# gMLP, gated delta rule, memory cross-attention, output projection, residual and norm

A Trainium2 kernel in Tile, and a series of changes to it. Each change is traced through the code, then its result is given.

The kernel normalises 1024 token rows in two halves of 512, transposes them, and keeps each half on chip as an F32R high part and an F32R remainder (ahi, alo). proj streams weight pieces through the rings wraw, whi and wlo and accumulates three products per k tile into one PSUM bank; smaller steps are queued on the list later and issued after the next projection's matmuls. Each half computes a gMLP branch, cross-attention over 256 memory rows whose keys and values pass through the DRAM tile kv_d, and eight delta-rule heads with their state in st, and stores the mixed columns in mix_d. A last pass multiplies mix_d by w_out, adds x, and applies the final norm. Tile dependencies and the slot counts of each tag order the engines and the DMA queues.

## The inputs

The reference program's inputs, by name, type and shape:

~~~text
x: float32 [1, 1024, 2048]
mem: float32 [1, 256, 2048]
ln_g: float32 [1, 2048]
w_in: float32 [1, 2048, 6672]
gmlp_ln_g: float32 [1, 512]
gmlp_ln_b: float32 [1, 512]
gmlp_ws: float32 [1, 4, 128, 128]
gmlp_bs: float32 [1, 4, 128]
conv_w: float32 [1, 4, 3072]
dn_a_log: float32 [1, 8]
dn_dt_bias: float32 [1, 8]
dn_norm_g: float32 [1, 128]
mem_norm_g: float32 [1, 2048]
w_mem_kv: float32 [1, 2048, 1024]
w_out: float32 [1, 2048, 2048]
final_g: float32 [2048]
~~~

## The kernel

This version passes the check below.

~~~python
import math
from contextlib import ExitStack
import concourse.bass as bass
import concourse.tile as tile
from concourse import mybir
from concourse.masks import make_identity
from concourse._compat import with_exitstack
F32 = mybir.dt.float32
F32R = mybir.dt.float32r
AF = mybir.ActivationFunctionType
ALU = mybir.AluOpType
AX = mybir.AxisListType
PSUM = bass.MemoryType.PSUM
DRAM = bass.MemoryType.DRAM
P = 128
D = 2048
KT = D // P
NQ = 4
SEQ = 1024
HT = 512
NT = HT // P
NMEM = 256
GW, DW, XW = 512, 1024, 512
NG, NH, NX = 4, 8, 4
EPS = 1e-6
C_U, C_V, C_Z = 0, GW, 2 * GW
C_Q = 3 * GW
C_K = C_Q + DW
C_DV = C_K + DW
C_DZ = C_DV + DW
C_AB = C_DZ + DW
C_CQ = C_AB + 2 * NH
C_CZ = C_CQ + XW
KP = 4
NEG = -1.0e30
GELU_C = math.sqrt(2.0 / math.pi)
@with_exitstack
def kernel_body(
    ctx: ExitStack,
    tc: tile.TileContext,
    x: bass.AP,
    mem: bass.AP,
    ln_g: bass.AP,
    w_in: bass.AP,
    gmlp_ln_g: bass.AP,
    gmlp_ln_b: bass.AP,
    gmlp_ws: bass.AP,
    gmlp_bs: bass.AP,
    conv_w: bass.AP,
    dn_a_log: bass.AP,
    dn_dt_bias: bass.AP,
    dn_norm_g: bass.AP,
    mem_norm_g: bass.AP,
    w_mem_kv: bass.AP,
    w_out: bass.AP,
    final_g: bass.AP,
    out: bass.AP,
):
    nc = tc.nc
    x, mem, w_in, out = x[0], mem[0], w_in[0], out[0]
    w_mem_kv, w_out, conv_w = w_mem_kv[0], w_out[0], conv_w[0]
    cst = ctx.enter_context(tc.tile_pool(name="cst", bufs=1))
    act = ctx.enter_context(tc.tile_pool(name="act", bufs=1))
    wp = ctx.enter_context(tc.tile_pool(name="wp", bufs=1))
    dr = ctx.enter_context(tc.tile_pool(name="dr", bufs=1, space=DRAM))
    uid = [0]
    def T(pool, shape, tag, bufs, dt=F32):
        uid[0] += 1
        return pool.tile(list(shape), dt, name=f"{tag}_{uid[0]}", tag=tag, bufs=bufs)
    def C(shape, name):
        return cst.tile(list(shape), F32, name=name, tag=name)
    def bc(ap, n):
        return ap.unsqueeze(ap.ndim).to_broadcast(list(ap.shape) + [n])
    def rep(ap, n):
        return ap.unsqueeze(1).to_broadcast([ap.shape[0], n, ap.shape[1]])
    V, S, G, PE = nc.vector, nc.scalar, nc.gpsimd, nc.tensor
    pp = ctx.enter_context(tc.tile_pool(name="pp", bufs=1))
    ps = ctx.enter_context(tc.tile_pool(name="ps", bufs=1, space=PSUM))
    def acc():
        return T(ps, [P, HT], "acc", 2)
    def tpb():
        return T(ps, [P, HT], "tp", 2)
    def dnb():
        return T(ps, [P, HT], "dn", 4)
    def load_rows(src, tag):
        xh = [T(pp, [P, 2, HT], tag, 2) for _ in range(2)]
        for c2 in range(2):
            nc.sync.dma_start(
                xh[c2], src[:, c2 * 2 * HT : (c2 + 1) * 2 * HT].rearrange("p (c n) -> p c n", n=HT)
            )
        return xh
    mem_rows = [load_rows(mem[0:P], "inv")]
    rows = C([P, P], "rows")
    nc.sync.dma_start(rows[0:96], conv_w.rearrange("k (c p) -> (k c) p", p=P))
    nc.sync.dma_start(rows[96:112], ln_g[0].rearrange("(c p) -> c p", p=P))
    nc.sync.dma_start(rows[112:128], mem_norm_g[0].rearrange("(c p) -> c p", p=P))
    mem_rows.append(load_rows(mem[P : 2 * P], "gt2"))
    ident = C([P, P], "ident")
    make_identity(nc, ident)
    ones = C([P, P], "ones")
    G.memset(ones, 1.0)
    utri = C([P, P], "utri")
    G.affine_select(out=utri, in_=ones, compare_op=ALU.is_ge, fill=0.0, base=0,
                    pattern=[[1, P]], channel_multiplier=-1)
    mneg = C([P, P], "mneg")
    G.memset(mneg, 0.0)
    G.affine_select(out=mneg, in_=mneg, compare_op=ALU.is_ge, fill=NEG, base=0,
                    pattern=[[1, P]], channel_multiplier=-1)
    mhalf = C([P, 32], "mhalf")
    G.memset(mhalf, -0.5)
    def rsqrt_to(o, a):
        G.tensor_tensor(out=o, in0=a, in1=mhalf[:, : a.shape[1]], op=ALU.pow)
    rows2 = C([9, P], "rows2")
    nc.sync.dma_start(rows2[0:4], gmlp_ln_g[0].rearrange("(c p) -> c p", p=P))
    nc.sync.dma_start(rows2[4:8], gmlp_ln_b[0].rearrange("(c p) -> c p", p=P))
    nc.sync.dma_start(rows2[8:9], dn_norm_g)
    dtb = C([P, NH], "dtb")
    nc.sync.dma_start(dtb, dn_dt_bias[0].partition_broadcast(P))
    nal = C([P, NH], "nal")
    nc.sync.dma_start(nal, dn_a_log[0].partition_broadcast(P))
    S.activation(nal, nal, AF.Exp)
    V.tensor_scalar(nal, nal, -1.0, None, op0=ALU.mult)
    pt = tpb()
    PE.transpose(pt[:, 0:P], rows, ident)
    PE.transpose(pt[:, P : P + 9], rows2, ident[0:9, 0:9])
    cw = C([P, 96], "cw")
    V.tensor_scalar(cw, pt[:, 0:96], 0.5, None, op0=ALU.mult)
    gcol = C([P, 32], "gcol")
    V.tensor_copy(gcol, pt[:, 96:128])
    col2 = C([P, 9], "col2")
    V.tensor_scalar(col2[:, 0:8], pt[:, P : P + 8], 0.25, None, op0=ALU.mult)
    V.tensor_scalar(col2[:, 8:9], pt[:, P + 8 : P + 9], 0.5, None, op0=ALU.mult)
    abf = T(pp, [P, KT, 16], "E", 2)
    nc.sync.dma_start(abf, w_in[:, C_AB : C_AB + 16].rearrange("(k p) c -> p k c", p=P))
    abw = cst.tile([P, KT * 32 + 96], F32R, name="abw", tag="abw")
    V.tensor_scalar(abw[:, KT * 32 :], ident[:, 0:96], 0.0, None, op0=ALU.mult)
    abv = abw[:, 0 : KT * 32].rearrange("p (k c) -> p k c", c=32)
    S.copy(abv[:, :, 0:16], abf)
    V.tensor_tensor(out=abv[:, :, 16:32], in0=abf, in1=abv[:, :, 0:16], op=ALU.subtract)
    halo = C([P, 24, 3], "halo")
    V.memset(halo, 0.0)
    st = [C([P, P], f"st{h}") for h in range(NH)]
    for h in range(NH):
        V.memset(st[h], 0.0)
    mix_d = [dr.tile([KT, P, HT], F32, name=f"mixd{h}", tag=f"mixd{h}") for h in range(2)]
    hT_d = dr.tile([KT, P, HT], F32, name="hTd", tag="hTd")
    later = []
    def split_to(hi, lo, src, eng=None):
        S.copy(hi, src)
        (eng or G).tensor_tensor(out=lo, in0=src, in1=hi, op=ALU.subtract)
    def w_piece(src, eng=None, rawtag=None):
        raw = T(pp, src.shape, *rawtag) if rawtag else T(wp, src.shape, "wraw", 4)
        nc.sync.dma_start(raw, src)
        hi = T(wp, src.shape, "whi", 5, F32R)
        lo = T(wp, src.shape, "wlo", 5, F32R)
        split_to(hi, lo, raw, eng)
        return hi, lo
    def proj(w, c0, rhs, engs=(None,)):
        n = rhs(0)[0].shape[-1]
        a = acc()
        todo = later[:]
        later.clear()
        for kp in range(KT // KP):
            hi, lo = w_piece(
                w[kp * KP * P : (kp + 1) * KP * P, c0 : c0 + P].rearrange("(k p) c -> p k c", p=P),
                engs[kp % len(engs)],
            )
            for kk in range(KP):
                k = kp * KP + kk
                rh, rl = rhs(k)
                PE.matmul(a[:, :n], hi[:, kk], rh, start=k == 0, stop=False)
                PE.matmul(a[:, :n], hi[:, kk], rl, start=False, stop=False)
                PE.matmul(a[:, :n], lo[:, kk], rh, start=False, stop=k == KT - 1)
        for fn in todo:
            fn()
        return a
    def flush():
        while later:
            later.pop(0)()
    def norm_rows(xh):
        xt = [xh[c // 2][:, c % 2] for c in range(4)]
        ss = T(pp, [P, 4], "ss", 4)
        for c in range(4):
            jk = T(pp, [P, HT], "jk", 1)
            S.activation(jk, xt[c], AF.Square, accum_out=ss[:, c : c + 1])
        r = T(pp, [P, 2], "rr", 4)
        V.tensor_reduce(r[:, 0:1], ss, axis=AX.X, op=ALU.add)
        V.tensor_scalar(r[:, 0:1], r[:, 0:1], 1.0 / D, EPS, op0=ALU.mult, op1=ALU.add)
        rsqrt_to(r[:, 1:2], r[:, 0:1])
        for c in range(4):
            V.tensor_scalar(xt[c], xt[c], r[:, 1:2], None, op0=ALU.mult)
        return xt
    def spread(xt, g0, put):
        for q in range(NQ):
            tp = tpb()
            for k in range(4):
                PE.transpose(tp[:, k * P : (k + 1) * P], xt[q][:, k * P : (k + 1) * P], ident)
            hg = T(pp, [P, 4, P], "tn", 3)
            V.tensor_tensor(
                out=hg, in0=tp.rearrange("p (k t) -> p k t", t=P),
                in1=bc(gcol[:, g0 + 4 * q : g0 + 4 * q + 4], P), op=ALU.mult,
            )
            put(q, hg)
    def act_quads(n=HT):
        his = [T(act, [P, 4, HT], "ahi", 4, F32R) for _ in range(NQ)]
        los = [T(act, [P, 4, HT], "alo", 4, F32R) for _ in range(NQ)]
        return his, los
    mhi, mlo = [], []
    for i in range(KT // 2):
        mhi.append(T(pp, [P, 2, NMEM], ("kT", "qT")[i % 2], 4, F32R))
        mlo.append(T(pp, [P, 2, NMEM], ("vs", "kd")[i % 2], 4, F32R))
    def mrhs(k):
        return mhi[k // 2][:, k % 2], mlo[k // 2][:, k % 2]
    for mt in range(2):
        xt = norm_rows(mem_rows[mt])
        def put_mem(q, hg, mt=mt):
            for k in range(2):
                sl = slice(mt * P, (mt + 1) * P)
                split_to(mhi[2 * q + k][:, :, sl], mlo[2 * q + k][:, :, sl], hg[:, 2 * k : 2 * k + 2], (V, G)[k])
        spread(xt, 16, put_mem)
    his0, los0 = act_quads()
    def prep0(tt):
        xt = norm_rows(load_rows(x[tt * P : (tt + 1) * P], ("ut2", "inv", "gt2", "ut2")[tt]))
        def put(q, hg):
            sl = slice(tt * P, (tt + 1) * P)
            split_to(his0[q][:, :, sl], los0[q][:, :, sl], hg, (V, G)[q % 2])
        spread(xt, 0, put)
    kv_d = dr.tile([2, NX, P, 2, NMEM], F32, name="kvd", tag="kvd")
    for h in range(NX):
        a = proj(w_mem_kv, h * P, mrhs, (None, V))
        t = T(pp, [P, 2, NMEM], "zg", 4, F32R)
        split_to(t[:, 0], t[:, 1], a[:, :NMEM], V)
        nc.sync.dma_start(kv_d[0, h], t.bitcast(F32))
        if h % 2 == 0:
            prep0(h // 2)
    for h in range(NX):
        a = proj(w_mem_kv, XW + h * P, mrhs, (None, V))
        vt = T(pp, [P, NMEM], "E", 2)
        S.copy(vt, a[:, :NMEM])
        def turn(h=h, vt=vt):
            tp = dnb()
            for mt in range(2):
                PE.transpose(tp[:, mt * P : (mt + 1) * P], vt[:, mt * P : (mt + 1) * P], ident)
            t = T(pp, [P, 2, NMEM], "zg", 4, F32R)
            split_to(t[:, 0], t[:, 1], tp[:, :NMEM], V)
            nc.sync.dma_start(kv_d[1, h], t.bitcast(F32))
        later.append(turn)
        if h % 2 == 0:
            prep0(2 + h // 2)
    wsT = [C([P, P], f"wsT{g}") for g in range(NG)]
    bt = [C([P, P], f"bt{g}") for g in range(NG)]
    def gmlp_consts():
        bsb = T(pp, [P, NG * P], "E", 2)
        nc.sync.dma_start(bsb, gmlp_bs[0].rearrange("g t -> (g t)").partition_broadcast(P))
        V.tensor_scalar(bsb, bsb, 0.25, None, op0=ALU.mult)
        wt = T(pp, [P, NG, P], "E", 2)
        nc.sync.dma_start(wt, gmlp_ws[0].rearrange("g t s -> t g s"))
        tp = dnb()
        for g in range(NG):
            PE.transpose(tp[:, g * P : (g + 1) * P], wt[:, g], ident)
        for g in range(NG):
            V.tensor_tensor(out=wsT[g], in0=tp[:, g * P : (g + 1) * P], in1=utri, op=ALU.mult)
        tp = dnb()
        for g in range(NG):
            sl = slice(g * P, (g + 1) * P)
            PE.matmul(tp[:, sl], ones, wsT[g], start=True, stop=True)
            V.scalar_tensor_tensor(bt[g], tp[:, sl], col2[:, 4 + g : 5 + g], bsb[:, sl], op0=ALU.mult, op1=ALU.add)
    later.append(gmlp_consts)
    def prep1(tt):
        xt = norm_rows(load_rows(x[HT + tt * P : HT + (tt + 1) * P], ("inv", "gt2")[tt % 2]))
        def put(q, hg):
            nc.sync.dma_start(
                hT_d[4 * q : 4 * q + 4, :, tt * P : (tt + 1) * P].rearrange("k p n -> p k n"), hg
            )
        spread(xt, 0, put)
    RTAGS = (
        (("kT", 4, 1), ("qT", 4, 1)) * 2
        + (("E", 2, 1), ("E", 2, 1), ("gt2", 2, 2), ("E", 2, 1), ("E", 2, 1), ("inv", 2, 2), ("inv", 2, 2), ("gt2", 2, 2)),
        (("gt2", 2, 2), ("inv", 2, 2), ("ut2", 2, 2), ("gt2", 2, 2), ("inv", 2, 2), ("ut2", 2, 2)) * 2,
    )
    def reload(src, tags):
        his, los = act_quads()
        k, i = 0, 0
        while k < KT:
            tag, bufs, n = tags[i]
            raw = T(pp, [P, n, HT], tag, bufs)
            nc.sync.dma_start(raw, src[k : k + n].rearrange("k p n -> p k n"))
            for kk in range(n):
                split_to(his[k // 4][:, k % 4], los[k // 4][:, k % 4], raw[:, kk], (V, G)[k % 2])
                k += 1
            i += 1
        return his, los
    def half(hf, his, los):
        def rhs(k):
            return his[k // 4][:, k % 4], los[k // 4][:, k % 4]
        def project(c0):
            return proj(w_in, c0, rhs)
        def store_mix(k, t):
            nc.sync.dma_start(mix_d[hf][k], t)
        def tanh_gate(a, o):
            t = T(pp, [P, HT], "tn", 3)
            S.activation(t, a, AF.Tanh, scale=0.5)
            V.scalar_tensor_tensor(o, t, 1.0, a, op0=ALU.add, op1=ALU.mult)
        def to_tokens(src):
            tp = tpb()
            for tt in range(NT):
                PE.transpose(tp[:, tt * P : (tt + 1) * P], src[:, tt * P : (tt + 1) * P], ident)
            return tp.rearrange("p (t c) -> p t c", c=P)
        def gelu2(a, o):
            S.copy(o, a)
            t = T(pp, [P, HT], "tn", 3)
            S.activation(t, o, AF.Square)
            V.tensor_scalar(t, t, 0.044715 * GELU_C, GELU_C, op0=ALU.mult, op1=ALU.add)
            V.tensor_tensor(out=t, in0=t, in1=o, op=ALU.mult)
            S.activation(t, t, AF.Tanh)
            V.scalar_tensor_tensor(o, t, 1.0, o, op0=ALU.add, op1=ALU.mult)
        vk = [T(pp, [P, GW], tag, 4) for tag in ("ai", "ai", "kd", "kd")]
        for g in range(NG):
            a = project(C_V + g * P)
            gv = T(pp, [P, HT], "vs", 4)
            gelu2(a, gv)
            def turn(g=g, gv=gv):
                tp = to_tokens(gv)
                for tt in range(NT):
                    S.copy(vk[tt][:, g * P : (g + 1) * P], tp[:, tt])
            later.append(turn)
            if hf == 0:
                later.append(lambda g=g: prep1(g))
        def layer_norm():
            for tt in range(NT):
                bst = T(pp, [P, 6], "bst", 2)
                V.bn_stats(bst, vk[tt])
                mvr = T(pp, [P, 3], "mvr", 2)
                V.bn_aggr(mvr[:, 0:2], bst)
                V.tensor_scalar(mvr[:, 1:2], mvr[:, 1:2], 4.0 * EPS, None, op0=ALU.add)
                rsqrt_to(mvr[:, 2:3], mvr[:, 1:2])
                V.tensor_scalar(vk[tt], vk[tt], mvr[:, 0:1], mvr[:, 2:3], op0=ALU.subtract, op1=ALU.mult)
        later.append(layer_norm)
        for g in range(NG):
            u = T(pp, [P, HT], "qT", 4)
            gelu2(project(C_U + g * P), u)
            z = T(pp, [P, HT], "kT", 4)
            tanh_gate(project(C_Z + g * P), z)
            V.tensor_tensor(out=z, in0=z, in1=u, op=ALU.mult)
            def gate(g=g, u=u, z=z):
                d = tpb()
                for tt in range(NT):
                    PE.matmul(d[:, tt * P : (tt + 1) * P], vk[tt][:, g * P : (g + 1) * P], wsT[g],
                              start=True, stop=True)
                V.scalar_tensor_tensor(u.rearrange("p (t c) -> p t c", c=P), d.rearrange("p (t c) -> p t c", c=P),
                                       col2[:, g : g + 1], rep(bt[g], NT), op0=ALU.mult, op1=ALU.add)
                V.tensor_tensor(out=u, in0=u, in1=z, op=ALU.mult)
                store_mix(g, u)
            later.append(gate)
        sm = 1.0 / math.sqrt(P)
        mkT, mv = [], []
        for i in range(NX // 2):
            for j, (tag, to) in enumerate((("gt2", mkT), ("ut2", mv))):
                t = T(pp, [P, 2, 2, NMEM], tag, 2, F32R)
                nc.gpsimd.dma_start(t, kv_d[j, 2 * i : 2 * i + 2].rearrange("h p s m -> p h s m"))
                to += [t[:, 0], t[:, 1]]
        for h in range(NX):
            cq = [T(pp, [P, HT], "kT", 4, F32R) for _ in range(2)]
            split_to(*cq, project(C_CQ + h * P), V)
            pT = [[T(pp, [P, HT], tag, 4, F32R) for tag in ("vs", "kd")] for _ in range(2)]
            def scores(h=h, cq=cq, pT=pT):
                for t2 in range(2):
                    d = tpb()
                    for j in range(2):
                        tt = 2 * t2 + j
                        sl = slice(tt * P, (tt + 1) * P)
                        dj = d[:, j * NMEM : (j + 1) * NMEM]
                        PE.matmul(dj, cq[0][:, sl], mkT[h][:, 0], start=True, stop=False)
                        PE.matmul(dj, cq[0][:, sl], mkT[h][:, 1], start=False, stop=False)
                        PE.matmul(dj, cq[1][:, sl], mkT[h][:, 0], start=False, stop=True)
                    dv = d.rearrange("p (j m) -> p j m", m=NMEM)
                    mx = T(pp, [P, 4], "mx", 4)
                    V.tensor_reduce(mx[:, 0:2], dv, axis=AX.X, op=ALU.max)
                    V.tensor_scalar(mx[:, 0:2], mx[:, 0:2], -sm, None, op0=ALU.mult)
                    pr = T(pp, [P, 2, NMEM], "E", 2)
                    for j in range(2):
                        S.activation(pr[:, j], dv[:, j], AF.Exp, bias=mx[:, j : j + 1], scale=sm,
                                     accum_out=mx[:, 2 + j : 3 + j])
                    V.reciprocal(mx[:, 2:4], mx[:, 2:4])
                    V.tensor_tensor(out=pr, in0=pr, in1=bc(mx[:, 2:4], NMEM), op=ALU.mult)
                    tp = tpb()
                    for m in range(2):
                        for j in range(2):
                            PE.transpose(tp[:, (2 * m + j) * P : (2 * m + j + 1) * P],
                                         pr[:, j, m * P : (m + 1) * P], ident)
                    for m in range(2):
                        sl = slice(t2 * 2 * P, (t2 + 1) * 2 * P)
                        split_to(pT[m][0][:, sl], pT[m][1][:, sl], tp[:, 2 * m * P : (2 * m + 2) * P], V)
            later.append(scores)
            z = T(pp, [P, HT], "qT", 4)
            tanh_gate(project(C_CZ + h * P), z)
            def mixin(h=h, pT=pT, z=z):
                d = tpb()
                for m in range(2):
                    PE.matmul(d, mv[h][:, 0, m * P : (m + 1) * P], pT[m][0], start=m == 0, stop=False)
                    PE.matmul(d, mv[h][:, 0, m * P : (m + 1) * P], pT[m][1], start=False, stop=False)
                    PE.matmul(d, mv[h][:, 1, m * P : (m + 1) * P], pT[m][0], start=False, stop=m == 1)
                V.scalar_tensor_tensor(z, d, 0.5, z, op0=ALU.mult, op1=ALU.mult)
                store_mix(NG + NH + h, z)
            later.append(mixin)
        NU = NT * NH
        a = acc()
        for k in range(KT):
            rh, rl = rhs(k)
            wk = abw[:, k * 32 : k * 32 + P]
            PE.matmul(a, wk, rh, start=k == 0, stop=False)
            PE.matmul(a, wk, rl, start=False, stop=k == KT - 1)
        ab = T(pp, [32, HT], "tn", 3)
        S.copy(ab, a[0:32])
        sc = T(pp, [P, 12, NT, NH], "sc", 1)
        beta, gg, gc, egl, edk, ngb = (sc[:, i] for i in range(6))
        w0, w1, w2, w3, w4, egc = (sc[:, i] for i in range(6, 12))
        gc_d = dr.tile([NT, NH, P], F32, name=f"gcd{hf}", tag=f"gcd{hf}")
        def decays():
            tp = tpb()
            for tt in range(NT):
                PE.transpose(tp[:, tt * 32 : tt * 32 + 32], ab[:, tt * P : (tt + 1) * P], ident[0:32, 0:32])
            abt = T(pp, [P, NT, 2 * NH], "abt", 1)
            tpv = tp[:, 0 : NT * 32].rearrange("p (t c) -> p t c", c=32)
            S.copy(abt, tpv[:, :, 0 : 2 * NH])
            V.tensor_tensor(out=abt, in0=abt, in1=tpv[:, :, 2 * NH :], op=ALU.add)
            S.activation(beta, abt[:, :, NH:], AF.Tanh, scale=0.5)
            V.tensor_scalar(beta, beta, 1.0, 0.5, op0=ALU.add, op1=ALU.mult)
            V.tensor_tensor(out=w0, in0=abt[:, :, 0:NH], in1=rep(dtb, NT), op=ALU.add)
            S.activation(w1, w0, AF.Abs)
            S.activation(w1, w1, AF.Exp, scale=-1.0)
            V.tensor_scalar(w2, w1, 2.0, None, op0=ALU.add)
            V.reciprocal(w2, w2)
            V.tensor_tensor(out=w2, in0=w1, in1=w2, op=ALU.mult)
            V.tensor_tensor(out=w3, in0=w2, in1=w2, op=ALU.mult)
            V.tensor_scalar(w4, w3, 1.0 / 15.0, None, op0=ALU.mult)
            for c in (13.0, 11.0, 9.0, 7.0, 5.0, 3.0):
                V.scalar_tensor_tensor(w4, w4, 1.0 / c, w3, op0=ALU.add, op1=ALU.mult)
            V.scalar_tensor_tensor(w4, w4, 1.0, w2, op0=ALU.add, op1=ALU.mult)
            V.tensor_scalar(w0, w0, 0.0, None, op0=ALU.max)
            V.scalar_tensor_tensor(w0, w4, 2.0, w0, op0=ALU.mult, op1=ALU.add)
            V.tensor_tensor(out=gg, in0=w0, in1=rep(nal, NT), op=ALU.mult)
            dp = dnb()
            ggf = gg.rearrange("p t h -> p (t h)")
            PE.matmul(dp[:, 0:NU], utri, ggf, start=True, stop=True)
            PE.matmul(dp[:, NU : 2 * NU], ones, ggf, start=True, stop=True)
            gcf = gc.rearrange("p t h -> p (t h)")
            V.tensor_copy(gcf, dp[:, 0:NU])
            S.activation(egl.rearrange("p t h -> p (t h)"), dp[:, NU : 2 * NU], AF.Exp)
            V.tensor_tensor(out=edk.rearrange("p t h -> p (t h)"), in0=dp[:, NU : 2 * NU], in1=gcf, op=ALU.subtract)
            S.activation(edk, edk, AF.Exp)
            S.activation(egc, gc, AF.Exp)
            V.tensor_scalar(ngb, egc, -1.0, None, op0=ALU.mult)
            tp = tpb()
            PE.transpose(tp[0:NU, 0:P], gcf, ident)
            gr = T(pp, [NU, P], "gr", 1)
            V.tensor_copy(gr, tp[0:NU, 0:P])
            nc.sync.dma_start(gc_d.rearrange("t h p -> (t h) p"), gr)
        later.append(decays)
        def conv(which, h, o):
            ct = which * NH + h
            a = project((C_Q, C_K, C_DV)[which] + h * P)
            xr = T(pp, [P, HT + 3], "xr", 2)
            V.tensor_copy(xr[:, 0:3], halo[:, ct])
            S.copy(xr[:, 3:], a)
            V.tensor_copy(halo[:, ct], xr[:, HT : HT + 3])
            w = [cw[:, k * 24 + ct : k * 24 + ct + 1] for k in range(4)]
            V.tensor_scalar(o, xr[:, 0:HT], w[0], None, op0=ALU.mult)
            for k in range(1, 4):
                V.scalar_tensor_tensor(o, xr[:, k : k + HT], w[k], o, op0=ALU.mult, op1=ALU.add)
            t = T(pp, [P, HT], "tn", 3)
            S.activation(t, o, AF.Tanh)
            V.scalar_tensor_tensor(o, t, 1.0, o, op0=ALU.add, op1=ALU.mult)
        def sumsq(o, src):
            for tt in range(NT):
                jk = T(pp, [P, P], "jq", 1)
                S.activation(jk, src[:, tt], AF.Square, accum_out=o[:, tt : tt + 1])
        def qk(h, q, k, hs, gt):
            qt = to_tokens(q)
            sumsq(hs[:, 0], qt)
            kt = to_tokens(k)
            sumsq(hs[:, 1], kt)
            kd = T(pp, [P, NT, P], "kd", 4)
            V.tensor_tensor(out=kd, in0=kt, in1=bc(edk[:, :, h], P), op=ALU.mult)
            V.tensor_scalar(hs[:, 0:2], hs[:, 0:2], EPS, None, op0=ALU.add)
            V.reciprocal(hs[:, 3], hs[:, 1])
            V.tensor_tensor(out=hs[:, 3], in0=hs[:, 3], in1=beta[:, :, h], op=ALU.mult)
            V.tensor_scalar(hs[:, 2], hs[:, 3], -1.0, None, op0=ALU.mult)
            rsqrt_to(hs[:, 4], hs[:, 1])
            V.tensor_tensor(out=hs[:, 4], in0=hs[:, 4], in1=hs[:, 1], op=ALU.mult)
            e = T(pp, [P, NT, P], "E", 2)
            nc.sync.dma_start(e, gc_d[:, h].partition_broadcast(P))
            eg = T(pp, [P, NT, P], "tn", 3)
            S.activation(eg, e, AF.Exp)
            for tt in range(NT):
                V.scalar_tensor_tensor(e[:, tt], e[:, tt], gc[:, tt, h : h + 1], mneg,
                                       op0=ALU.subtract, op1=ALU.min)
            S.activation(e, e, AF.Exp)
            ch = T(pp, [P, NT, 2, P], "inv", 2, F32R)
            cl = T(pp, [P, NT, 2, P], "inv", 2, F32R)
            for i, src in enumerate((k, q)):
                split_to(ch[:, :, i], cl[:, :, i], src.rearrange("p (t c) -> p t c", c=P))
            ai = T(pp, [P, NT, P], "ai", 4)
            for t2 in range(NT // 2):
                d = dnb()
                for j in range(2):
                    tt = 2 * t2 + j
                    dd = d[:, j * 2 * P : (j + 1) * 2 * P]
                    PE.matmul(dd, ch[:, tt, 0], ch[:, tt], start=True, stop=False)
                    PE.matmul(dd, ch[:, tt, 0], cl[:, tt], start=False, stop=False)
                    PE.matmul(dd, cl[:, tt, 0], ch[:, tt], start=False, stop=True)
                dv = d.rearrange("p (t s c) -> p t s c", s=2, c=P)
                for j in range(2):
                    tt = 2 * t2 + j
                    V.scalar_tensor_tensor(gt[:, tt], dv[:, j, 0], hs[:, 2, tt : tt + 1], e[:, tt],
                                           op0=ALU.mult, op1=ALU.mult)
                ts = slice(2 * t2, 2 * t2 + 2)
                V.tensor_tensor(out=ai[:, ts], in0=dv[:, :, 1], in1=e[:, ts], op=ALU.mult)
            V.tensor_tensor(out=q, in0=q, in1=eg.rearrange("p t c -> p (t c)"), op=ALU.mult)
            return kd, ai
        def inverse(gt):
            gd = T(pp, [32, 32, 32], "inv", 2)
            gv = gt.rearrange("p h t i -> p (h t) i")
            gdr = T(dr, [32, 32, 32], "gdr", 2)
            for b in range(4):
                sl = slice(b * 32, (b + 1) * 32)
                nc.sync.dma_start(gdr[b * 8 : (b + 1) * 8].rearrange("c j i -> j c i"), gv[sl, :, sl])
            nc.sync.dma_start(gd, gdr)
            ti = T(pp, [32, 32, 32], "inv", 2)
            tmp = T(pp, [32, 256], "tn", 3)
            G.memset(ti, 0.0)
            G.affine_select(out=ti, in_=ti, compare_op=ALU.not_equal, fill=1.0, base=0,
                            pattern=[[1, 32], [-1, 32]], channel_multiplier=0)
            for j in range(31):
                n, m = 31 - j, j + 1
                tv = tmp[:, 0 : n * m].rearrange("p (n m) -> p n m", m=m)
                V.tensor_tensor(out=tv, in0=bc(gd[:, j, j + 1 :], m), in1=rep(ti[:, j, 0:m], n), op=ALU.mult)
                V.tensor_tensor(out=ti[:, j + 1 :, 0:m], in0=ti[:, j + 1 :, 0:m], in1=tv, op=ALU.add)
            V.tensor_copy(gd.rearrange("p i m -> p m i"), ti)
            tdr = T(dr, [32, 32, 32], "tdr", 2)
            nc.sync.dma_start(tdr, ti)
            udr = T(dr, [32, 32, 32], "udr", 2)
            nc.sync.dma_start(udr, gd)
            return tdr, udr
        def levels(gt, tdr, udr):
            NB = 2 * NT
            g = gt.rearrange("p h t i -> p (h t) i")
            t = T(pp, [P, NB, 64], "tT", 1)
            ut = T(pp, [P, 2, NT, P], "ut2", 2)
            u = ut.rearrange("p h t i -> p (h t) i")
            G.memset(t[0:64], 0.0)
            G.memset(u, 0.0)
            for b in range(4):
                sl = slice(b * 32, (b + 1) * 32)
                if b < 3:
                    c0 = 32 * (b % 2)
                    nc.sync.dma_start(t[sl, :, c0 : c0 + 32], tdr[b * 8 : (b + 1) * 8].rearrange("c i j -> i c j"))
                nc.sync.dma_start(u[sl, :, sl], udr[b * 8 : (b + 1) * 8].rearrange("c i j -> i c j"))
            y = T(pp, [P, NB, 32], "yT", 1)
            d = dnb()
            d32 = d[:, 0 : NB * 32].rearrange("p (c m) -> p c m", m=32)
            for c in range(NB):
                for b in (0, 64):
                    PE.matmul(d32[b + 32 : b + 64, c], g[b : b + 32, c, b + 32 : b + 64], t[b : b + 32, c, 0:32],
                              start=True, stop=True)
            for b in (0, 64):
                S.copy(y[b + 32 : b + 64], d32[b + 32 : b + 64])
            du = dnb()
            d32 = du[:, 0 : NB * 32].rearrange("p (c m) -> p c m", m=32)
            for c in range(NB):
                for b in (0, 64):
                    PE.matmul(d32[b : b + 32, c], y[b + 32 : b + 64, c], u[b + 32 : b + 64, c, b + 32 : b + 64],
                              start=True, stop=True)
                PE.matmul(d32[32:64, c], u[32:64, c, 32:64], y[32:64, c], start=True, stop=True)
            for b in (0, 64):
                V.tensor_copy(u[b : b + 32, :, b + 32 : b + 64], d32[b : b + 32])
            S.copy(t[32:64, :, 0:32], d32[32:64])
            y2 = T(pp, [P, NB, 64], "y2", 1)
            d = dnb()
            d64 = d.rearrange("p (c m) -> p c m", m=64)
            for c in range(NB):
                PE.matmul(d64[64:P, c], g[0:64, c, 64:P], t[0:64, c], start=True, stop=True)
            S.copy(y2[64:P], d64[64:P])
            d = dnb()
            d64 = d.rearrange("p (c m) -> p c m", m=64)
            for c in range(NB):
                PE.matmul(d64[0:64, c], y2[64:P, c], u[64:P, c, 64:P], start=True, stop=True)
            V.tensor_copy(u[0:64, :, 64:P], d64[0:64])
            return ut
        def v_rows(v, hs):
            vs = T(pp, [P, NT, P], "vs", 4)
            V.tensor_tensor(out=vs, in0=to_tokens(v), in1=bc(hs[:, 4], P), op=ALU.mult)
            return vs
        def scan(h, q, k, kd, hs, ai, u, vs):
            s = st[h]
            for tt in range(NT):
                sl = slice(tt * P, (tt + 1) * P)
                d = dnb()
                PE.matmul(d[:, 0:P], k[:, sl], s, start=True, stop=True)
                r3 = T(pp, [P, P], "r3", 2)
                V.scalar_tensor_tensor(r3, d[:, 0:P], ngb[:, tt, h : h + 1], vs[:, tt],
                                       op0=ALU.mult, op1=ALU.add)
                d = dnb()
                PE.matmul(d[:, 0:P], u[:, tt], r3, start=True, stop=True)
                w = T(pp, [P, P], "ww", 2)
                S.activation(w, d[:, 0:P], AF.Copy, scale=hs[:, 3, tt : tt + 1])
                d = dnb()
                PE.matmul(d[:, 0:P], q[:, sl], s, start=True, stop=False)
                PE.matmul(d[:, 0:P], ai[:, tt], w, start=False, stop=True)
                S.copy(vs[:, tt], d[:, 0:P])
                d2 = dnb()
                PE.matmul(d2[:, 0:P], kd[:, tt], w, start=True, stop=True)
                V.scalar_tensor_tensor(s, s, egl[:, tt, h : h + 1], d2[:, 0:P], op0=ALU.mult, op1=ALU.add)
        def heads_out(h, hs, ob, z):
            sumsq(hs[:, 5], ob)
            V.reciprocal(hs[:, 6], hs[:, 0])
            V.tensor_scalar(hs[:, 6], hs[:, 6], 1.0 / P, None, op0=ALU.mult)
            V.tensor_tensor(out=hs[:, 7], in0=hs[:, 6], in1=hs[:, 5], op=ALU.mult)
            V.tensor_scalar(hs[:, 7], hs[:, 7], 1.0 / P, EPS, op0=ALU.mult, op1=ALU.add)
            V.tensor_scalar(hs[:, 8], hs[:, 0], float(P), None, op0=ALU.mult)
            V.tensor_tensor(out=hs[:, 8], in0=hs[:, 7], in1=hs[:, 8], op=ALU.mult)
            rsqrt_to(hs[:, 9], hs[:, 8])
            V.tensor_tensor(out=ob, in0=ob, in1=bc(hs[:, 9], P), op=ALU.mult)
            tp = dnb()
            for tt in range(NT):
                PE.transpose(tp[:, tt * P : (tt + 1) * P], ob[:, tt], ident)
            V.scalar_tensor_tensor(z, tp, col2[:, 8:9], z, op0=ALU.mult, op1=ALU.mult)
            store_mix(NG + h, z)
        for p in range(NH // 2):
            hp = (2 * p, 2 * p + 1)
            gt = T(pp, [P, 2, NT, P], "gt2", 2)
            qs, ks, hss, rest = [], [], [], []
            vss = [None, None]
            for i, h in enumerate(hp):
                q = T(pp, [P, HT], "qT", 4)
                conv(0, h, q)
                k = T(pp, [P, HT], "kT", 4)
                conv(1, h, k)
                hs = T(pp, [P, 10, NT], "hs", 4)
                qs.append(q)
                ks.append(k)
                hss.append(hs)
                later.append(lambda h=h, q=q, k=k, hs=hs, i=i: rest.append(qk(h, q, k, hs, gt[:, i])))
            for i, h in enumerate(hp):
                v = T(pp, [P, HT], "tn", 3)
                conv(2, h, v)
                def v_later(i=i, v=v):
                    vss[i] = v_rows(v, hss[i])
                later.append(v_later)
            inv = inverse(gt)
            def gate(i):
                z = T(pp, [P, HT], "zg", 4)
                tanh_gate(project(C_DZ + hp[i] * P), z)
                return z
            zs = [gate(0)]
            ut = levels(gt, *inv)
            for i, h in enumerate(hp):
                kd, ai = rest[i]
                scan(h, qs[i], ks[i], kd, hss[i], ai, ut[:, i], vss[i])
            zs.append(gate(1))
            for i, h in enumerate(hp):
                fn = lambda h=h, hs=hss[i], ob=vss[i], z=zs[i]: heads_out(h, hs, ob, z)
                later.append(lambda fn=fn: later.append(fn))
        flush()
    half(0, his0, los0)
    half(1, *reload(hT_d, RTAGS[0]))
    fg = [T(pp, [P, HT], "ai", 4) for _ in range(4)]
    for c in range(4):
        nc.sync.dma_start(fg[c], final_g[c * HT : (c + 1) * HT].partition_broadcast(P))
    for hf in range(2):
        his, los = reload(mix_d[hf], RTAGS[hf])
        ys = [[None] * 4 for _ in range(NT)]
        ssy = [T(pp, [P, 4], "ssy", 8) for _ in range(NT)]
        def finish(tt, hf=hf, ys=ys, ssy=ssy):
            r = T(pp, [P, 2], "ry", 4)
            V.tensor_reduce(r[:, 0:1], ssy[tt], axis=AX.X, op=ALU.add)
            V.tensor_scalar(r[:, 0:1], r[:, 0:1], 1.0 / D, EPS, op0=ALU.mult, op1=ALU.add)
            rsqrt_to(r[:, 1:2], r[:, 0:1])
            r0 = hf * HT + tt * P
            for c in range(4):
                y = ys[tt][c]
                if c % 2:
                    S.activation(y, y, AF.Copy, scale=r[:, 1:2])
                else:
                    V.tensor_scalar(y, y, r[:, 1:2], None, op0=ALU.mult)
                nc.sync.dma_start(out[r0 : r0 + P, c * HT : (c + 1) * HT], y)
        for c in range(4):
            cs = slice(c * HT, (c + 1) * HT)
            first, last = hf == 0 and c == 0, hf == 1 and c == 3
            for tts in ((0, 1), (2, 3)) if first or last else ((0, 1, 2, 3),):
                if first or last:
                    aa = [acc() for _ in tts]
                elif (hf * 4 + c) % 2:
                    aa = [tpb(), tpb(), acc(), acc()]
                else:
                    aa = [dnb() for _ in tts]
                def product(i, tt, k, hi, lo):
                    sl = slice(tt * P, (tt + 1) * P)
                    mh, ml = his[k // 4][:, k % 4, sl], los[k // 4][:, k % 4, sl]
                    PE.matmul(aa[i], mh, hi, start=k == 0, stop=False)
                    PE.matmul(aa[i], mh, lo, start=False, stop=False)
                    PE.matmul(aa[i], ml, hi, start=False, stop=k == KT - 1)
                held = []
                for k in range(KT):
                    w = w_piece(w_out[k * P : (k + 1) * P, cs], (G, V)[k % 2], ("tn", 3) if k % 2 else None)
                    if later and k % 3 == 2:
                        later.pop(0)()
                    if last and k >= KT - 4:
                        held.append((k, *w))
                    else:
                        for i, tt in enumerate(tts):
                            product(i, tt, k, *w)
                for i, tt in enumerate(tts):
                    for w in held:
                        product(i, tt, *w)
                for i, tt in enumerate(tts):
                    y = T(pp, [P, HT], (("kT", "qT"), ("vs", "kd"))[c % 2][tt // 2], 4)
                    xr = T(pp, [P, HT], "E", 2)
                    r0 = hf * HT + tt * P
                    nc.sync.dma_start(xr, x[r0 : r0 + P, cs])
                    V.tensor_tensor(out=y, in0=aa[i], in1=xr, op=ALU.add)
                    jk = T(pp, [P, HT], "jk", 1)
                    S.activation(jk, y, AF.Square, accum_out=ssy[tt][:, c : c + 1])
                    (V if last else G).tensor_tensor(out=y, in0=y, in1=fg[c], op=ALU.mult)
                    ys[tt][c] = y
                    if last:
                        finish(tt)
                    elif c == 3:
                        later.append(lambda tt=tt, finish=finish: finish(tt))
_INS = ['x', 'mem', 'ln_g', 'w_in', 'gmlp_ln_g', 'gmlp_ln_b', 'gmlp_ws', 'gmlp_bs', 'conv_w', 'dn_a_log',
        'dn_dt_bias', 'dn_norm_g', 'mem_norm_g', 'w_mem_kv', 'w_out', 'final_g']
_OUTS = [((1, 1024, 2048), 'float32')]
def kernel(**inputs):
    import numpy as _np
    import concourse.bacc as _bacc
    import concourse.tile as _tile
    from concourse import mybir as _mybir
    from concourse.bass_utils import run_bass_kernel_spmd as _run
    nc = _bacc.Bacc("TRN2", target_bir_lowering=False, num_devices=1)
    arrays, args = {}, []
    for name in _INS:
        a = _np.ascontiguousarray(inputs[name])
        arrays[f"in_{name}_dram"] = a
        args.append(nc.dram_tensor(f"in_{name}_dram", a.shape, _mybir.dt.from_np(a.dtype), kind="ExternalInput").ap())
    for i, (shape, dtype) in enumerate(_OUTS):
        dt = _mybir.dt.from_np(_np.dtype(dtype))
        args.append(nc.dram_tensor(f"out_{i}_dram", shape, dt, kind="ExternalOutput").ap())
    with _tile.TileContext(nc) as tc:
        kernel_body(tc, *args)
    r = _run(nc, [arrays], core_ids=[0])
    got = tuple(r.results[0][f"out_{i}_dram"] for i in range(len(_OUTS)))
    return got[0]
~~~

## The check

Each version is built for the chip and then run in the instruction-level simulator with its race detector on. The run must end, and the outputs must be finite and agree with the reference within bounds. A version can fail by a data race (a PSUM bank conflict among them), a semaphore race, a deadlock, NaN or inf, wrong values, a read of memory that it has not written, or a refusal by the build. The simulator fills memory that was never written with NaN and refuses most reads of bytes that still belong to an earlier tile. Tile gives a tile its slot at its first write; tiles of one tag take their slots in the order in which the code first writes them, while other ready work may be reordered; a deadlock over slots is found when the kernel is built.

## Change 1, to the kernel above

~~~diff
--- before.py
+++ after.py
@@ -357,7 +357,7 @@
         for i in range(NX // 2):
             for j, (tag, to) in enumerate((("gt2", mkT), ("ut2", mv))):
                 t = T(pp, [P, 2, 2, NMEM], tag, 2, F32R)
-                nc.gpsimd.dma_start(t, kv_d[j, 2 * i : 2 * i + 2].rearrange("h p s m -> p h s m"))
+                nc.sync.dma_start(t, kv_d[j, 2 * i : 2 * i + 2].rearrange("h p s m -> p h s m"))
                 to += [t[:, 0], t[:, 1]]
         for h in range(NX):
             cq = [T(pp, [P, HT], "kT", 4, F32R) for _ in range(2)]
~~~

The change issues the loads of mkT and mv from kv_d on nc.sync instead of nc.gpsimd. Two things are to be checked: whether a load from the F32 tile kv_d into the F32R tile t is a transfer that the nc.sync queue may carry, and whether each load still follows the nc.sync stores of kv_d that it reads.

kv_d is declared `dr.tile([2, NX, P, 2, NMEM], F32, name="kvd", tag="kvd")`, and the load's destination is `t = T(pp, [P, 2, 2, NMEM], tag, 2, F32R)`. The source is therefore float32 and the destination float32r. Neither side is bitcast, whereas the stores read `t.bitcast(F32)` and so have float32 on both sides. A DMA between different dtypes is a cast even when the elements are equally wide, and only a DMA issued from GpSimd may cast. nc.sync is a hardware-generated queue, so it may not carry this load.

The stores of kv_d[0, h] are issued in the first NX loop. Those of kv_d[1, h] are issued in turn, the last of which leaves later in the first project of half(0). All eight precede the loads in the code, and the read-after-write dependency on kv_d holds each load for the completion of the stores that it reads. The order is sound.

The dtype alone decides. The load with i = 0 and j = 0 in half(0), into tag gt2, is the first one built, and the build refuses it.

Verdict: the build refuses it.

Result: the version was refused by the build.

~~~text
ValueError: only gpsimd can initiate dmas that cast (dtypes that differ, or float32r to float32r), but attempted to cast in_=AP(tensor=Tile(name='kvd_293', shape=VecI64([2, 4, 128, 2, 256]), dtype=dt.float32, base_partition=0, manual_sbuf_range=None, manual_base_name=None, donated_from=None), offset=0, ap=[[512, 128], [65536, 2], [256, 2], [1, 256]], const_val=None, runtime_checks=(), dep_tracking_offset=None) to out=AP(tensor=Tile(name='gt2_510_2453', shape=VecI64([128, 2, 2, 256]), dtype=dt.float32r, base_partition=0, manual_sbuf_range=None, manual_base_name=None, donated_from=None), offset=0, ap=[[1024, 128], [512, 2], [256, 2], [1, 256]], const_val=None, runtime_checks=(), dep_tracking_offset=None)
  line 749, in kernel: kernel_body(tc, *args)
  line 665, in kernel_body: half(0, his0, los0)
[cut]
~~~

## Change 2, to the kernel above

~~~diff
--- before.py
+++ after.py
@@ -149,10 +149,10 @@
         S.copy(hi, src)
         (eng or G).tensor_tensor(out=lo, in0=src, in1=hi, op=ALU.subtract)
     def w_piece(src, eng=None, rawtag=None):
-        raw = T(pp, src.shape, *rawtag) if rawtag else T(wp, src.shape, "wraw", 4)
+        raw = T(pp, src.shape, *rawtag) if rawtag else T(wp, src.shape, "wraw", 3)
         nc.sync.dma_start(raw, src)
-        hi = T(wp, src.shape, "whi", 5, F32R)
-        lo = T(wp, src.shape, "wlo", 5, F32R)
+        hi = T(wp, src.shape, "whi", 4, F32R)
+        lo = T(wp, src.shape, "wlo", 4, F32R)
         split_to(hi, lo, raw, eng)
         return hi, lo
     def proj(w, c0, rhs, engs=(None,)):
@@ -225,25 +225,25 @@
             sl = slice(tt * P, (tt + 1) * P)
             split_to(his0[q][:, :, sl], los0[q][:, :, sl], hg, (V, G)[q % 2])
         spread(xt, 0, put)
-    kv_d = dr.tile([2, NX, P, 2, NMEM], F32, name="kvd", tag="kvd")
+    mkT, mv = [], []
     for h in range(NX):
         a = proj(w_mem_kv, h * P, mrhs, (None, V))
-        t = T(pp, [P, 2, NMEM], "zg", 4, F32R)
-        split_to(t[:, 0], t[:, 1], a[:, :NMEM], V)
-        nc.sync.dma_start(kv_d[0, h], t.bitcast(F32))
+        t = C([P, NMEM], f"mkT{h}")
+        S.copy(t, a[:, :NMEM])
+        mkT.append(t)
         if h % 2 == 0:
             prep0(h // 2)
     for h in range(NX):
         a = proj(w_mem_kv, XW + h * P, mrhs, (None, V))
         vt = T(pp, [P, NMEM], "E", 2)
         S.copy(vt, a[:, :NMEM])
-        def turn(h=h, vt=vt):
+        t = C([P, 2, P], f"mv{h}")
+        mv.append(t)
+        def turn(vt=vt, t=t):
             tp = dnb()
             for mt in range(2):
                 PE.transpose(tp[:, mt * P : (mt + 1) * P], vt[:, mt * P : (mt + 1) * P], ident)
-            t = T(pp, [P, 2, NMEM], "zg", 4, F32R)
-            split_to(t[:, 0], t[:, 1], tp[:, :NMEM], V)
-            nc.sync.dma_start(kv_d[1, h], t.bitcast(F32))
+            S.copy(t, tp[:, :NMEM].rearrange("p (m e) -> p m e", e=P))
         later.append(turn)
         if h % 2 == 0:
             prep0(2 + h // 2)
@@ -353,26 +353,17 @@
                 store_mix(g, u)
             later.append(gate)
         sm = 1.0 / math.sqrt(P)
-        mkT, mv = [], []
-        for i in range(NX // 2):
-            for j, (tag, to) in enumerate((("gt2", mkT), ("ut2", mv))):
-                t = T(pp, [P, 2, 2, NMEM], tag, 2, F32R)
-                nc.gpsimd.dma_start(t, kv_d[j, 2 * i : 2 * i + 2].rearrange("h p s m -> p h s m"))
-                to += [t[:, 0], t[:, 1]]
         for h in range(NX):
-            cq = [T(pp, [P, HT], "kT", 4, F32R) for _ in range(2)]
-            split_to(*cq, project(C_CQ + h * P), V)
-            pT = [[T(pp, [P, HT], tag, 4, F32R) for tag in ("vs", "kd")] for _ in range(2)]
+            cq = T(pp, [P, HT], "kT", 4)
+            S.copy(cq, project(C_CQ + h * P))
+            pT = [T(pp, [P, HT], "vs", 4) for _ in range(2)]
             def scores(h=h, cq=cq, pT=pT):
                 for t2 in range(2):
                     d = tpb()
                     for j in range(2):
                         tt = 2 * t2 + j
-                        sl = slice(tt * P, (tt + 1) * P)
-                        dj = d[:, j * NMEM : (j + 1) * NMEM]
-                        PE.matmul(dj, cq[0][:, sl], mkT[h][:, 0], start=True, stop=False)
-                        PE.matmul(dj, cq[0][:, sl], mkT[h][:, 1], start=False, stop=False)
-                        PE.matmul(dj, cq[1][:, sl], mkT[h][:, 0], start=False, stop=True)
+                        PE.matmul(d[:, j * NMEM : (j + 1) * NMEM], cq[:, tt * P : (tt + 1) * P], mkT[h],
+                                  start=True, stop=True)
                     dv = d.rearrange("p (j m) -> p j m", m=NMEM)
                     mx = T(pp, [P, 4], "mx", 4)
                     V.tensor_reduce(mx[:, 0:2], dv, axis=AX.X, op=ALU.max)
@@ -389,17 +380,14 @@
                             PE.transpose(tp[:, (2 * m + j) * P : (2 * m + j + 1) * P],
                                          pr[:, j, m * P : (m + 1) * P], ident)
                     for m in range(2):
-                        sl = slice(t2 * 2 * P, (t2 + 1) * 2 * P)
-                        split_to(pT[m][0][:, sl], pT[m][1][:, sl], tp[:, 2 * m * P : (2 * m + 2) * P], V)
+                        S.copy(pT[m][:, t2 * 2 * P : (t2 + 1) * 2 * P], tp[:, 2 * m * P : (2 * m + 2) * P])
             later.append(scores)
             z = T(pp, [P, HT], "qT", 4)
             tanh_gate(project(C_CZ + h * P), z)
             def mixin(h=h, pT=pT, z=z):
                 d = tpb()
                 for m in range(2):
-                    PE.matmul(d, mv[h][:, 0, m * P : (m + 1) * P], pT[m][0], start=m == 0, stop=False)
-                    PE.matmul(d, mv[h][:, 0, m * P : (m + 1) * P], pT[m][1], start=False, stop=False)
-                    PE.matmul(d, mv[h][:, 1, m * P : (m + 1) * P], pT[m][0], start=False, stop=m == 1)
+                    PE.matmul(d, mv[h][:, m], pT[m], start=m == 0, stop=m == 1)
                 V.scalar_tensor_tensor(z, d, 0.5, z, op0=ALU.mult, op1=ALU.mult)
                 store_mix(NG + NH + h, z)
             later.append(mixin)
~~~

The change keeps the memory keys and values in F32 cst tiles instead of kv_d, runs cross-attention as plain F32 matmuls, and shortens wraw, whi and wlo by one slot each. Two things are to be checked: whether the eight new cst tiles fit in SBUF beside the shortened rings, and whether four slots of whi and wlo suffice for the pieces in held.

Each mkT tile is 256 F32 values and each mv tile 2 × 128, so the eight tiles take 8 KiB per partition and bring cst from 14.4 to 22.4 KiB. A weight piece is 2 KiB, so wp holds (3 + 4 + 4) × 2 = 22 KiB. act holds eight tiles of 8 KiB, 64 KiB. In pp, inv, gt2 and ut2 take 24 KiB, the six tags kT, qT, vs, kd, zg and ai, of four 2 KiB slots each, take 48, E, tn, jk, tT, yT, y2, r3 and ww take 19, and the small tags 8.3. The sum is 207.7 KiB. The Trainium skill's page "SBUF — State Buffer" gives 224 − 16 = 208 KiB, so everything fits.

held collects k = 12 to 15, exactly four pieces. Piece 12 reuses the slot of piece 8, whose products were issued at once, and piece 15 that of piece 11. The held products need no fifth piece, so four slots suffice.

The F32 matmuls keep the layouts: mkT[h] has channels on partitions, and mv[h][:, m] has memory rows.

Verdict: it passes the check.

Result: the version passed the check.

## Change 3, on top of change 2

~~~diff
--- before.py
+++ after.py
@@ -149,10 +149,10 @@
         S.copy(hi, src)
         (eng or G).tensor_tensor(out=lo, in0=src, in1=hi, op=ALU.subtract)
     def w_piece(src, eng=None, rawtag=None):
-        raw = T(pp, src.shape, *rawtag) if rawtag else T(wp, src.shape, "wraw", 3)
+        raw = T(pp, src.shape, *rawtag) if rawtag else T(wp, src.shape, "wraw", 4)
         nc.sync.dma_start(raw, src)
-        hi = T(wp, src.shape, "whi", 4, F32R)
-        lo = T(wp, src.shape, "wlo", 4, F32R)
+        hi = T(wp, src.shape, "whi", 5, F32R)
+        lo = T(wp, src.shape, "wlo", 5, F32R)
         split_to(hi, lo, raw, eng)
         return hi, lo
     def proj(w, c0, rhs, engs=(None,)):
~~~

The change returns wraw to four slots and whi and wlo to five, while mkT and mv stay in cst. Two things are to be checked: whether the pools wp, cst, act and pp together stay within the usable SBUF of a partition, and whether every slot of the lengthened rings is released by instructions that do not wait on a later piece.

A weight piece is 2 KiB per partition, so the restored rings make wp (4 + 5 + 5) × 2 = 28 KiB. act holds four ahi and four alo tiles of 8 KiB, 64 KiB. cst holds 14.4 KiB of older tiles and, as in the version it starts from, eight mkT and mv tiles of 1 KiB, 22.4 KiB in all. These three pools take 114.4 KiB. The Trainium skill's page "SBUF — State Buffer" gives 224 KiB less 16 KiB of descriptor scratch, 208 KiB, which leaves under 94 KiB for pp.

pp's tags need more: inv, gt2 and ut2 take 24 KiB, kT, qT, vs, kd, zg and ai 48, E 4, tn 6, jk 2, tT, yT and y2 5, r3 and ww 2, and the small tags 8.3. That is over 99 KiB, and the total is about 213.7 KiB.

The rings themselves would turn. A piece's twelve matmuls in proj read no other piece, and held keeps four pieces of five slots. The build never gets that far, because it cannot place pp.

Verdict: the build refuses it.

Result: the version was refused by the build.

~~~text
ValueError: Not enough space for pool "pp" with 99.3125 kb per partition, max_allocated=0 in MemoryType.SB. There was 93.4375 kb per partition left
  Pool allocated at kernel.py:77
  line 737, in kernel: kernel_body(tc, *args)
~~~

## Change 4, to the kernel above

~~~diff
--- before.py
+++ after.py
@@ -315,17 +315,17 @@
             S.activation(t, t, AF.Tanh)
             V.scalar_tensor_tensor(o, t, 1.0, o, op0=ALU.add, op1=ALU.mult)
         vk = [T(pp, [P, GW], tag, 4) for tag in ("ai", "ai", "kd", "kd")]
-        for g in range(NG):
-            a = project(C_V + g * P)
-            gv = T(pp, [P, HT], "vs", 4)
-            gelu2(a, gv)
-            def turn(g=g, gv=gv):
-                tp = to_tokens(gv)
-                for tt in range(NT):
-                    S.copy(vk[tt][:, g * P : (g + 1) * P], tp[:, tt])
-            later.append(turn)
-            if hf == 0:
-                later.append(lambda g=g: prep1(g))
+        aa = [tpb(), tpb(), acc(), acc()]
+        for k in range(KT):
+            hi, lo = w_piece(w_in[k * P : (k + 1) * P, C_V : C_V + GW])
+            rh, rl = rhs(k)
+            for tt in range(NT):
+                sl = slice(tt * P, (tt + 1) * P)
+                PE.matmul(aa[tt], rh[:, sl], hi, start=k == 0, stop=False)
+                PE.matmul(aa[tt], rh[:, sl], lo, start=False, stop=False)
+                PE.matmul(aa[tt], rl[:, sl], hi, start=False, stop=k == KT - 1)
+        for tt in (2, 3, 0, 1):
+            gelu2(aa[tt], vk[tt])
         def layer_norm():
             for tt in range(NT):
                 bst = T(pp, [P, 6], "bst", 2)
@@ -339,6 +339,8 @@
         for g in range(NG):
             u = T(pp, [P, HT], "qT", 4)
             gelu2(project(C_U + g * P), u)
+            if hf == 0:
+                later.append(lambda g=g: prep1(g))
             z = T(pp, [P, HT], "kT", 4)
             tanh_gate(project(C_Z + g * P), z)
             V.tensor_tensor(out=z, in0=z, in1=u, op=ALU.mult)
~~~

The change computes the gMLP V projection token-major into four PSUM banks, applies gelu2 straight into vk, and queues prep1 after each C_U projection. Two things are to be checked: whether aa[tt] holds the tokens and channels that layer_norm and gate expect in vk[tt], and whether the deferred prep1 calls get their inv and gt2 slots and fill hT_d before reload.

`PE.matmul(aa[tt], rh[:, sl], hi, start=k == 0, stop=False)` has 128 tokens of k tile k as the stationary operand and 512 V channels as the moving one. Row p of aa[tt] is thus token tt × 128 + p, and column c is channel C_V + c. layer_norm takes statistics over the 512 columns of vk[tt], and gate reads vk[tt][:, g * P : (g + 1) * P], so both find what they expect. Each aa[tt] fills one 2 KiB bank and is its only group. gelu2 empties the two acc banks first, ahead of project(C_U).

prep1(g) is queued after project(C_U + g * P) and runs inside project(C_Z + g * P). Calls 0 and 2 take both inv slots, and calls 1 and 3 both gt2 slots. Each slot's last earlier readers are transposes that stand before the call in the code. prep1(3) runs before the mkT tiles are first written to gt2.

The four calls write columns tt * P to (tt + 1) * P of all sixteen k tiles, so hT_d is full before reload, which depends on those stores.

Verdict: it passes the check.

Result: the version passed the check.

## Change 5, on top of change 4

~~~diff
--- before.py
+++ after.py
@@ -354,6 +354,8 @@
                 V.tensor_tensor(out=u, in0=u, in1=z, op=ALU.mult)
                 store_mix(g, u)
             later.append(gate)
+            if hf == 0:
+                later.append(lambda g=g: prep1(g))
         sm = 1.0 / math.sqrt(P)
         mkT, mv = [], []
         for i in range(NX // 2):
~~~

The change queues one more prep1(g) on later after each gate in the first half, keeping the call queued after the C_U projection. Two things are to be checked: whether each added prep1 can obtain its inv or gt2 slots without waiting on mkT readers that come behind it, and whether the repeated writes of hT_d leave the right rows before reload.

later after project(C_Z + 3 * P) holds gate(3) and the added prep1(3). Next in the code come the kv_d loads, which write two gt2 tiles: the first holds mkT[0] and mkT[1], the second mkT[2] and mkT[3]. They fill both slots of gt2. project(C_CQ) for h = 0 then issues gate(3) and prep1(3), whose load_rows asks for two more gt2 tiles. The first slot is free only after scores(0) and scores(1) have read mkT[0] and mkT[1].

scores(0) is issued later, in project(C_CZ). Its `d = tpb()` has tag tp, and spread in prep1(3) writes four tp tiles ahead of it in the code. Tiles of one tag are first written in that order. Those transposes need rows that load_rows has not loaded, the load needs a gt2 slot, the slot needs scores(0), and scores(0) needs its tp tile. The circle is closed.

The repeated writes of hT_d would be harmless, since both calls with the same g store the same rows in the same columns. The added calls 0 to 2 run before the mkT loads. The added prep1(3) deadlocks.

Verdict: it deadlocks.

Result: the version deadlocked.

~~~text
DeadlockException: Deadlock detected!
Tile xr_817_3897 (needed by I-3898, InstTensorCopy from kernel.py::468) is waiting for a slot of tag 'xr' of pool 'pp' (bufs=2); all of that tag's slots are held by xr_766_3655, xr_782_3740.
Tile tT_1152_5555 (needed by I-5557, InstMemset from kernel.py::555) is waiting for a slot of tag 'tT' of pool 'pp' (bufs=1); all of that tag's slots are held by tT_911_4406.
Tile ut2_912_4407 (needed by I-4409, InstMemset from kernel.py::556) is waiting for a slot of tag 'ut2' of pool 'pp' (bufs=2); all of that tag's slots are held by ut2_551_2574, ut2_553_2578.
Tile gt2_570_2663 (needed by I-2665, InstDMACopy from kernel.py::88) is waiting for a slot of tag 'gt2' of pool 'pp' (bufs=2); all of that tag's slots are held by gt2_550_2572, gt2_552_2576.
[cut]
~~~

## Change 6, to the kernel above

~~~diff
--- before.py
+++ after.py
@@ -149,10 +149,10 @@
         S.copy(hi, src)
         (eng or G).tensor_tensor(out=lo, in0=src, in1=hi, op=ALU.subtract)
     def w_piece(src, eng=None, rawtag=None):
-        raw = T(pp, src.shape, *rawtag) if rawtag else T(wp, src.shape, "wraw", 4)
+        raw = T(pp, src.shape, *rawtag) if rawtag else T(wp, src.shape, "wraw", 3)
         nc.sync.dma_start(raw, src)
-        hi = T(wp, src.shape, "whi", 5, F32R)
-        lo = T(wp, src.shape, "wlo", 5, F32R)
+        hi = T(wp, src.shape, "whi", 4, F32R)
+        lo = T(wp, src.shape, "wlo", 4, F32R)
         split_to(hi, lo, raw, eng)
         return hi, lo
     def proj(w, c0, rhs, engs=(None,)):
~~~

The change shortens the weight rings by one slot each, wraw to three and whi and wlo to four, and alters nothing else. Two things are to be checked: whether four slots of whi and wlo hold all the pieces that held keeps until its products are issued, and whether proj can reuse each slot without waiting on a matmul that needs a later piece.

`if last and k >= KT - 4` is true for k = 12, 13, 14 and 15, so held keeps four pieces. At k = 12 the four slots of whi and wlo hold pieces 8 to 11, whose products were issued inside their own iterations, so each held piece takes a slot that an already issued product frees. After the k loop the products of all four run, with no further w_piece before them. The next group's piece 0 takes the slot of piece 12, whose products stand earlier in the code. Four slots are enough.

In proj a piece has KP = 4 k tiles and three matmuls for each. These twelve read that piece and rhs(k), accumulate into the bank a, and are issued before the next w_piece. The slot that piece n takes is thus freed by the matmuls of piece n − 4, all earlier in the code, and none of them reads a later piece. A wraw slot is freed by the two instructions of split_to, which wait on no slots but their own hi and lo. The code's own order satisfies every slot wait of the three rings.

Verdict: it passes the check.

Result: the version passed the check.
